# A change to a kernel

A Trainium2 kernel in raw Bass. Each change is traced through the code before it is run; then its result is given, and at the end why.

## The inputs

From the reference program:

~~~python
D_MODEL = 1024
BATCH = 1
SEQ = 512
DEPTH = 1
CHUNK = 64
MEM_LEN = 256
NORM_EPS = 1e-6
GN_EPS = 1e-5
LRU_W = 512
LRU_BLOCKS = 8
LRU_BW = LRU_W // LRU_BLOCKS
CONV_W = 4
LRU_C = 8.0
CA_HEADS = 8
CA_HD = 64
CA_PREV = 8
CA_BAND = (CA_PREV + 1) * CHUNK
REL_CLIP = 128
RET_HEADS = 8
RET_HD = 64
RET_VD = 64
DIFF_HEADS = 4
DIFF_HD = 64
DIFF_VD = 2 * DIFF_HD
Q_BLOCK = 128
MX_HEADS = 4
MX_HD = 128
N_GROUPS = 4
EXP_PER_GROUP = 8
N_EXPERTS = N_GROUPS * EXP_PER_GROUP
TOP_K = 2
D_EXPERT = 512
MOE_BLOCK = 256
N_BRANCH = 4
BRANCH_W = 512
SPLIT_WIDTHS = (
    LRU_W, LRU_W,
    CA_HEADS * CA_HD, CA_HEADS * CA_HD, CA_HEADS * CA_HD,
    RET_HEADS * RET_HD, RET_HEADS * RET_HD, RET_HEADS * RET_VD, RET_HEADS * RET_VD,
    DIFF_HEADS * 2 * DIFF_HD, DIFF_HEADS * 2 * DIFF_HD, DIFF_HEADS * DIFF_VD,
    N_BRANCH * D_MODEL,
)
IN_COLS = sum(SPLIT_WIDTHS)
kernel_name = "hybrid_lru_chunkattn_retention_diffattn_hmoe"
~~~

The reference program's inputs, by name, type and shape:

~~~text
x: float32 [1, 512, 1024]
mem: float32 [1, 256, 1024]
norm_mix: float32 [1, 1024]
w_in: float32 [1, 1024, 10240]
conv_w: float32 [1, 4, 512]
conv_b: float32 [1, 512]
lru_wa: float32 [1, 8, 64, 64]
lru_ba: float32 [1, 512]
lru_wx: float32 [1, 8, 64, 64]
lru_bx: float32 [1, 512]
lru_lambda: float32 [1, 512]
ca_rel_bias: float32 [1, 8, 257]
diff_lambda: float32 [1, 4, 64]
diff_subln: float32 [1, 128]
w_branch: float32 [1, 4, 512, 1024]
w_out: float32 [1, 1024, 1024]
norm_mem: float32 [1, 1024]
mem_norm: float32 [1024]
w_mq: float32 [1, 1024, 512]
w_mk: float32 [1, 1024, 512]
w_mv: float32 [1, 1024, 512]
w_mo: float32 [1, 512, 1024]
norm_ffn: float32 [1, 1024]
w_group: float32 [1, 1024, 4]
b_group: float32 [1, 4]
w_router: float32 [1, 1024, 32]
b_router: float32 [1, 32]
w1: float32 [1, 32, 1024, 512]
w3: float32 [1, 32, 1024, 512]
w2: float32 [1, 32, 512, 1024]
final_norm: float32 [1024]
~~~

## The kernel

This version passes the check below. Parts that the changes do not touch are left out, as marked.

~~~python
from contextlib import ExitStack
import numpy as np
import concourse.bass as bass
from concourse import mybir
F32 = mybir.dt.float32
F32R = mybir.dt.float32r
U32 = mybir.dt.uint32
I32 = mybir.dt.int32
ALU = mybir.AluOpType
ACT = mybir.ActivationFunctionType
AX_X = mybir.AxisListType.X
P = 128
D = 1024
N = 512
# ... lines 15 to 17 left out
T = N // P
BW = 512
KB = BW // P
HD = 64
# ... lines 22 to 24 left out
MX_HEADS = 4
GROUPS = 4
PER_GROUP = 8
EXPERTS = GROUPS * PER_GROUP
# ... lines 29 to 34 left out
NO_SLOT = 1 << 20
SLOTS = 2 * N
LOGITS = GROUPS + EXPERTS
BLOCKS = 8
# ... lines 39 to 41 left out
JOB_BLOCKS = EXPERTS * BLOCKS + 1
ROUTE_CONSTS = 3 * P + EXPERTS + 3 * JOB_BLOCKS + 2
# ... lines 44 to 46 left out
LIST = N + P
# ... lines 48 to 68 left out
class Steps:
    def __init__(self, eng, sem):
        self.eng, self.sem, self.n = eng, sem, 0
    def after(self, ins):
        self.n += 1
        ins.then_inc(self.sem, 1)
        self.eng.wait_ge(self.sem, self.n)
def trunk(nc, a, out):
    stack = ExitStack()
    with stack:
# ... lines 79 to 103 left out
        router_bias = rows[:, 0:LOGITS]
# ... lines 105 to 125 left out
        top = nc.sbuf_usable_end // 32 * 32
        cg = nc.alloc_sbuf_tensor_at("cg", [P, KB, N], F32, offset=top - T * BW * 4)
        mem_sb = nc.alloc_sbuf_tensor_at("mem_sb", [P, MEM // P, D], F32, offset=top - T * BW * 4)
        PIECES, PW = 6, KD * FF // 2
        DEPTH = 18
        PLACES = [10, 11, 0, 1, 2, 3, 12, 13, 14, 15, 4, 5, 6, 7, 8, 9, 16, 17]
        ring_at, beyond = hT_at, hT_at + DEPTH * PW * 4
# ... lines 133 to 150 left out
        class Area:
            def __init__(self, at, size):
                self.at, self.end = at, at + size
            def __call__(self, name, shape, dt=F32):
                size = 4
                for n in shape[1:]:
                    size *= n
                got = nc.alloc_sbuf_tensor_at(name, shape, dt, offset=self.at)
                self.at += -(-size // 32) * 32
# ... lines 160 to 166 stand in the diff
        h3T = [turned_area(f"h3T{b}", [P, KD, P]) for b in range(2)]
        squared, ffn_gain = scratch("squared", [P, D]), scratch("ffn_gain", [P, D])
        xn3 = [nc.alloc_sbuf_tensor_at(f"xn3_{b}", [P, D], F32, offset=ring_at + PW * 4 * 17 + D * 4 * b)
               for b in range(2)]
        rc = table_area("rc", [P, ROUTE_CONSTS])
        idx, idy = (table_area(n, [P, EXPERTS], U32) for n in ("idx", "idy"))
        idf, cnt = (table_area(n, [P, EXPERTS]) for n in ("idf", "cnt"))
        wsel, asg, destu = (table_area(n, [P, 2, T], dt) for n, dt in (("wsel", F32), ("asg", I32), ("destu", U32)))
        asg_no, gpad = table_area("asg_no", [P, 2, T]), table_area("gpad", [P, T, PER_GROUP])
        sums3 = table_area("sums3", [P, T])
        after_tables = table_area.at
        lg = table_area("lg", [P, T, LOGITS])
        w_rt = table_area("w_rt", [P, KD, LOGITS])
        fill = table_area("fill", [P, EXPERTS * LIST // P], I32)
        iota = rc[:, 2 * P:2 * P + EXPERTS]
        r0 = 2 * P + EXPERTS
        slot_no = rc[:, r0:r0 + P]
        r0 += P
        blk_thr, blk_at, blk_e = (rc[:, r0 + JOB_BLOCKS * i:r0 + JOB_BLOCKS * (i + 1)] for i in range(3))
        r0 += 3 * JOB_BLOCKS
        rank1, half_no = rc[:, r0:r0 + 1], rc[:, r0 + 1:r0 + 2]
        at_slot = work_area("at_slot", [P, 2 * T, P], F32R)
        before_ones = work_area("before_ones", [P, 2 * P], F32R)
# ... lines 190 to 205 stand in the diff
            if n < MIX_PIECES:
                return a["w_mix"][n].rearrange("(p k) n -> p k n", k=KD), CHUNK_W
            if n < OUT0:
# ... lines 209 to 220 left out
        def hi_weights(act, n):
            w = piece_of(n)[1]
            act.wait_ge(w_seen[n % 2], 16 * (n // 2 + 1))
            nc.scalar.copy(w_hi[n % 2][:, 0:w], w_raw[n % 2][:, 0:w]).then_inc(w_himade, 1)
        def lo_weights(dve, n):
            w = piece_of(n)[1]
            dve.wait_ge(w_himade, n + 1)
            nc.vector.tensor_tensor(w_lo[n % 2][:, 0:w], w_raw[n % 2][:, 0:w], w_hi[n % 2][:, 0:w].bitcast(F32),
                                    ALU.subtract).then_inc(w_split, 1)
        with ExitStack() as c:
# ... lines 231 to 257 left out
            o_m = [nc.alloc_sbuf_tensor_at(f"m_oT{j}", [P, MX_HEADS, N], F32R, offset=(m_at + 8192, v_at)[j])
                   for j in range(2)]
            p_m = [nc.alloc_sbuf_tensor_at(f"m_p{i}", [P, MEM], F32, offset=v_at + 8192 + 1024 * i) for i in range(3)]
            assert nc.sbuf_base <= table_area.end - 8 * KB_
# ... lines 262 to 267 left out
            over_head, gn_eps = sbuf(c, "c_over", [P, P]), sbuf(c, "c_eps", [P, 1])
            nmax_d, rsum_d = (sbuf(c, "d_" + n, [P, 2, U_D]) for n in ("nmax", "rsum"))
            coef, ms = (sbuf(c, "d_" + n, [P, U_D]) for n in ("coef", "ms"))
# ... lines 271 to 278 stand in the diff
            ps_tb, ps_ob, ps_yb = pa[2:4], pa[4], pa[4:6]
            ps_t, ps_o = pa[2], pa[3:5]
            ps_r, ps_i = pa[0:2], pa[2:4]
            ps_w = [pa[0:4], [pz[0], pz[1], pa[4], pa[5]]]
# ... lines 283 to 292 left out
            d_in, d_s, d_min, d_exp, d_at, d_t, d_pT, d_pv, d_o, d_v, d_sq, d_y, d_tp, d_hi, d_lo, d_lam, d_le = (
                sem("d_" + n) for n in ("in", "s", "min", "exp", "at", "t", "pT", "pv", "o", "var", "sqrt", "y", "tp",
# ... lines 295 to 298 left out
            x1_ss, x1_ms, x1_sq, x1_xn, x1_tp, x1_hi, x1_lo = (
                sem("x1_" + n) for n in ("ss", "ms", "sq", "xn", "tp", "hi", "lo"))
            mm_ss, mm_ms, mm_sq, mm_xn, mm_tp, mm_hi, mm_lo = (
                sem("mm_" + n) for n in ("ss", "ms", "sq", "xn", "tp", "hi", "lo"))
            x2_ss, x2_ms, x2_sq, x2_xn, x2_tp, x2_hi, x2_lo = (
                sem("x2_" + n) for n in ("ss", "ms", "sq", "xn", "tp", "hi", "lo"))
            e_s, e_mx, e_exp, e_nrm, e_t, e_pT, e_o, e_ohi, e_olo, e_mm, e_x = (
                sem("m_" + n) for n in ("s", "mx", "exp", "nrm", "t", "pT", "o", "ohi", "olo", "mm", "x"))
            r_c, r_ta, r_tb, r_ea, r_ed, r_lg, r_fl, r_fw, r_gm, r_ex, r_hot, r_pc, r_at, r_it, r_idx = (
                sem("r_" + n) for n in ("in", "turned_a", "turned_b", "h3_act", "h3_dve", "logits", "filled", "list",
# ... lines 309 to 311 left out
            s_dve = sem("mix_dve")
# ... lines 313 to 329 left out
            def finished(eng, n):
                if n < MIX_PIECES:
                    eng.wait_ge(z_mm, 2 * n + 2)
                elif n < OUT0:
                    eng.wait_ge(g_unit, n - MIX_PIECES + 1)
                elif n < MEM0:
# ... lines 336 to 341 stand in the diff
                elif place < 6:
                    eng.wait_ge(w_split, PIECES_ALL)
                elif place < 10 or place == 16:
                    eng.wait_ge(e_mm, 2 * T)
# ... lines 346 to 349 left out
                elif place < 16:
                    eng.wait_ge(e_o, MX_HEADS)
                else:
                    eng.wait_ge(r_tb, T)
# ... lines 354 to 392 left out
            def _(pool):
# ... lines 394 to 431 left out
                nc.gpsimd.memset(fill[:], NO_SLOT).then_inc(r_fl, 1)
                pool.wait_ge(r_fl, 1)
                pool.dma_start(list_dram.rearrange("(q s) o -> q (s o)", q=P), fill[:]).then_inc(r_fw, 16)
                pool.dma_start(ffn_gain[:], bass.AP(a["rows"].tensor, ROWS, [[0, P], [1, D]])).then_inc(r_c, 16)
                pool.dma_start(w_rt[:], a["w_route"].rearrange("(p k) n -> p k n", k=KD)).then_inc(r_c, 16)
# ... lines 437 to 452 stand in the diff
                pool.wait_ge(m_in, 16)
                pool.wait_ge(x_back, 16 * T)
            @block.tensor
            def _(pe):
                def passes(k, w, at):
                    hi, lo = w_hi[w][:, at:at + P], w_lo[w][:, at:at + P]
                    return (hT_hi[:, k, :], hi), (hT_hi[:, k, :], lo), (hT_lo[:, k, :], hi)
                def mix_beat(n, q):
# ... lines 461 to 465 left out
                    if n // 2 in TOK:
                        at = (2 * j + half) * P
# ... lines 468 to 481 left out
                def unit_beat(u, q):
# ... lines 483 to 504 left out
                    for k in range(KB):
                        o = (KD + k) * P
                        hi, lo = w_hi[b][:, o:o + P], w_lo[b][:, o:o + P]
# ... lines 508 to 519 left out
                def step_b(s):
                    if s < U_B // 2:
                        k, t = divmod(s, T)
                        wait_over(pe, b_min, 2 * s)
                        for e in range(2):
                            lo = e * HD
# ... lines 526 to 549 left out
                def step_c(s):
# ... lines 551 to 560 left out
                    if 0 <= k < U_C:
                        if s == 0:
                            pe.wait_ge(b_pT, U_B)
                        for j in (2 * r, 2 * r + 1):
                            wait_over(pe, c_p, 2 * (k * T + j) - 2)
                            for e in range(2):
                                lo = e * HD
# ... lines 568 to 642 left out
                def mem_beat(c_, q):
# ... lines 644 to 651 left out
                    for k in range(half * 4, half * 4 + 4):
# ... lines 653 to 655 left out
                        at = j * P
# ... lines 657 to 683 left out
                def values(h):
# ... lines 685 to 691 left out
                    for m in range(MT):
                        last = nc.tensor.matmul(pz[h % 2][:], vm[:, m, h * P:(h + 1) * P], pT_m[h][:, m, :],
                                                start=(m == 0), stop=(m == MT - 1))
                    last.then_inc(e_o, 1)
                def rows_turned_3(t):
                    pe.wait_ge(x2_xn, T + t + 1)
                    wait_over(pe, r_ea, t)
                    wait_over(pe, r_ed, t)
                    for k in range(KD):
                        last = nc.tensor.transpose(pa[4 + k // 4][:, k % 4 * P:(k % 4 + 1) * P], xn3[t % 2][:, k::KD],
                                                   ident[:])
                        if k % 4 == 3:
                            last.then_inc((r_ta, r_tb)[k // 4], 1)
# ... lines 705 to 714 stand in the diff
                norm_turn(x1_tp, xn, T, x1_xn, x1_lo, range(KD))
                for n in range(MIX_PIECES):
                    for q in range(4):
# ... lines 718 to 777 left out
                for g in range(2 * T):
                    t, half = divmod(g, 2)
                    wait_over(pe, e_x, g - 3)
                    for k in range(KB):
# ... lines 782 to 785 left out
                        at = k % 2 * D + half * BW
                        wh, wl = (w[k // 2][:, at:at + BW] for w in (w_hi, w_lo))
                        for m, (x, w) in enumerate(((0, wh), (0, wl), (1, wh))):
                            last = nc.tensor.matmul(pa[g % 4][:], o_m[x][:, k, t * P:(t + 1) * P], w,
                                                    start=(k == 0 and m == 0), stop=(k == KB - 1 and m == 2))
# ... lines 791 to 819 stand in the diff
                def hi_part(n):
                    if n < PIECES_ALL:
                        if n >= 2:
                            finished(act, n - 2)
                        hi_weights(act, n)
                def empty(n):
# ... lines 826 to 829 left out
                    else:
                        nc.scalar.copy(dst, src).then_inc(z_act, 1)
                def y_hi(s_tp, s_hi, at, k):
                    act.wait_ge(s_tp, k + 1)
                    nc.scalar.copy(zR[:, at + k, :], ps_y[:]).then_inc(s_hi, 1)
                def step_b(s):
                    if s < U_B // 2:
                        k, t = divmod(s, T)
                        w = (t + 1) * P
                        for e in range(2):
                            p, at = p_b[2 * (s % 2) + e][:, 0:w], (2 * k + e) * T + t
                            act.wait_ge(b_min, 2 * s + e + 1)
                            nc.scalar.activation(p, p, ACT.Exp, scale=-1.0, bias=nmax_b[:, at:at + 1],
                                                 accum_out=rsum_b[:, at:at + 1]).then_inc(b_exp, 1)
                    k, r = divmod(s - 6, T)
                    if r == 0 and 0 <= k < KB:
                        act.wait_ge(b_pv, 2 * T * (k + 1))
                        nc.scalar.copy(zR[:, BQ0 + k, :], ps_yb[k % 2][:]).then_inc(b_hi, 1)
                    if s < U_B // 2:
# ... lines 849 to 851 left out
                        for e in range(2):
                            p, at = p_b[2 * (s % 2) + e][:, 0:w], (2 * k + e) * T + t
                            nc.scalar.activation(p, p, ACT.Copy, scale=rsum_b[:, at:at + 1]).then_inc(b_nrm, 1)
                def step_c(s):
                    k, r = divmod(s - 4, 2)
                    if r == 0 and 0 <= k < KB:
                        act.wait_ge(c_y, k + 1)
                        nc.scalar.copy(zR[:, CQ0 + k, :], tg[k % 2][:]).then_inc(c_hi, 1)
# ... lines 860 to 890 left out
                def decay_terms():
                    nc.scalar.activation(sp_lam[:, 0, :], lru_lam, ACT.Abs).then_inc(l_e, 1)
                    act.wait_ge(l_e, 1)
                    nc.scalar.activation(sp_lam[:, 1, :], sp_lam[:, 0, :], ACT.Exp, scale=-1.0).then_inc(l_e, 1)
                    act.wait_ge(d_lam, 1)
                    nc.scalar.activation(lam[:, 0:2], lam[:, 0:2], ACT.Exp).then_inc(d_le, 1)
# ... lines 897 to 915 left out
                def lru_hi(t):
                    act.wait_ge(l_y, t + 1)
                    nc.scalar.copy(ya_hi[:, t, :], tr[:, t, :]).then_inc(l_hi, 1)
                def merged_hi(i):
                    act.wait_ge(g_sum, 2 * KD + i + 1)
                    nc.scalar.copy(m_hi[:, i, :], macc[:, i, :]).then_inc(g_hi, 1)
                def tanh(u):
# ... lines 923 to 927 left out
                    nc.scalar.activation(tg[u % 2][:], pz[0][:], ACT.Tanh, scale=0.5).then_inc(g_tanh, 1)
# ... lines 929 to 941 left out
                def mem_empty(c_):
                    act.wait_ge(z_mm, 2 * (MIX_PIECES + c_) + 1)
                    dst, src = mem_out(c_, 0)
                    nc.scalar.copy(dst, src).then_inc(z_act, 1)
# ... lines 946 to 950 left out
                def values_hi(h):
                    act.wait_ge(e_o, h + 1)
                    nc.scalar.copy(o_m[0][:, h, :], pz[h % 2][:]).then_inc(e_ohi, 1)
# ... lines 954 to 1041 left out
                def h3_in(t):
                    act.wait_ge(r_ta, t + 1)
                    wait_over(act, r_lg, t - 1)
                    nc.scalar.copy(h3T[t % 2][:, 0:4, :], pa[4][:].rearrange("p (k n) -> p k n", k=4)).then_inc(r_ea, 1)
                for t in range(T):
                    act.wait_ge(e_x, 2 * t + 2)
                    wait_over(act, x2_ss, (T + t) * (t > 0))
                    nc.scalar.activation(squared[:], x_sb[:, t, :], ACT.Square, accum_out=sums3[:, t:t + 1]
                                         ).then_inc(x2_ss, 1)
                    act.wait_ge(x2_ms, T + t + 1)
                    nc.scalar.activation(sums3[:, t:t + 1], sums3[:, t:t + 1], ACT.Sqrt).then_inc(x2_sq, 1)
                    if t:
                        h3_in(t - 1)
# ... lines 1055 to 1065 stand in the diff
                do = Steps(dve, s_dve)
                def lo_part(n):
                    if n < PIECES_ALL:
# ... lines 1069 to 1076 left out
                def y_lo(s_hi, s_lo, at, k):
                    dve.wait_ge(s_hi, k + 1)
                    nc.vector.tensor_tensor(zR[:, at + KB + k, :], ps_y[:], zR[:, at + k, :].bitcast(F32),
                                            ALU.subtract).then_inc(s_lo, 1)
                def step_b(s):
# ... lines 1082 to 1106 left out
                    if r == 0 and 0 <= k < KB:
                        dve.wait_ge(b_hi, k + 1)
                        nc.vector.tensor_tensor(zR[:, BK0 + k, :], ps_yb[k % 2][:], zR[:, BQ0 + k, :].bitcast(F32),
                                                ALU.subtract).then_inc(b_lo, 1)
# ... lines 1111 to 1129 left out
                def step_c(s):
                    k, r = divmod(s - 4, 2)
                    if r == 0 and 0 <= k < KB:
                        dve.wait_ge(c_hi, k + 1)
                        nc.vector.tensor_tensor(zR[:, CK0 + k, :], tg[k % 2][:], zR[:, CQ0 + k, :].bitcast(F32),
                                                ALU.subtract).then_inc(c_lo, 1)
# ... lines 1136 to 1160 left out
                def finish_d(h):
# ... lines 1162 to 1167 left out
                    nc.vector.tensor_tensor(o, o, subln.unsqueeze(1).to_broadcast(wide), ALU.mult).then_inc(d_y, 1)
                def step_d(s):
# ... lines 1170 to 1197 left out
                    if r == 0 and 0 <= h < DIFF_HEADS:
# ... lines 1199 to 1202 left out
                        nc.vector.tensor_tensor(o_d[h % 2][:], ps_o[h % 2][:].rearrange("p (t e) -> p t e", t=T),
                                                rs.unsqueeze(2).to_broadcast([P, T, P]), ALU.mult).then_inc(d_o, 1)
# ... lines 1205 to 1211 left out
                def lambdas():
                    for i in range(2):
                        ins = nc.vector.tensor_tensor_reduce(lamt[:], lam_vecs[:, 2 * i * HD:(2 * i + 1) * HD],
# ... lines 1215 to 1218 left out
                    ins.then_inc(d_lam, 1)
# ... lines 1220 to 1241 left out
                def convolve(t):
# ... lines 1243 to 1248 left out
                    for j in (2, 1, 0):
                        sh = 3 - j
                        ins = nc.vector.scalar_tensor_tensor(xc[:, t, sh:N], ax[:, t, 0:N - sh],
# ... lines 1252 to 1255 left out
                    ins.then_inc(l_xc, 1)
# ... lines 1257 to 1322 left out
                def step_m(s):
# ... lines 1324 to 1334 left out
                    if 0 <= s - 2 < U_M and (s - 2) % T == T - 1:
                        h = (s - 2) // T
                        dve.wait_ge(e_t, h * T + T)
                        for m in range(MT):
                            nc.vector.tensor_copy(pT_m[h][:, m, :], pa[2 + 2 * (h % 2) + m][:]).then_inc(e_pT, 1)
# ... lines 1340 to 1442 left out
                for h in range(MX_HEADS):
                    values_lo(h)
                def h3_in(t):
                    dve.wait_ge(r_tb, t + 1)
                    wait_over(dve, r_lg, t - 1)
                    nc.vector.tensor_copy(h3T[t % 2][:, 4:8, :], pa[5][:].rearrange("p (k n) -> p k n", k=4)
                                          ).then_inc(r_ed, 1)
# ... lines 1450 to 1455 stand in the diff
                        dve.wait_ge(e_mm, g + 1)
                        xh = x_sb[:, t, half * BW:(half + 1) * BW]
                        nc.vector.tensor_tensor(xh, pa[g % 4][:], xh, ALU.add).then_inc(e_x, 1)
                    if t:
                        h3_in(t - 1)
# ... lines 1461 to 1465 left out
                    if t > 1:
                        dve.wait_ge(r_tb, t - 1)
# ... lines 1468 to 1542 stand in the diff
            tn, h3 = act_area("tn", [FIRST, FF]), act_area("h3", [FIRST, FF])
            hd = [act_area(f"hd{b}", [FIRST, FF]) for b in range(2)]
            yoo = act_area("yoo", [P, FF])
            yo = [out_area(f"yo{b}", [P, FF]) for b in range(2)]
            xo = out_area("xo", [FIRST, D])
            ibl, ibx, iby = (few(n, [P, 1], U32) for n in ("ibl", "ibx", "iby"))
            ib2, e_of_job, gap, ss = (few(n, [P, k]) for n, k in (("ib2", 1), ("e_of_job", 1), ("gap", 1), ("f_ss", T)))
            idx2, idy2 = (few(n, [P, EXPERTS], U32) for n in ("idx2", "idy2"))
# ... lines 1551 to 1576 left out
            f_ld = [[sem(f"f_ld{ch}{t}") for t in range(T)] for ch in range(2)]
# ... lines 1578 to 1632 left out
            def _(sp):
# ... lines 1634 to 1667 left out
                for t in range(T):
                    for ch in range(2):
                        r = ch * N + t * P
                        sp.dma_start(y_of(t, ch), ys_dram[r:r + P, :]).then_inc(f_ld[ch][t], 16)
# ... lines 1672 to 1676 left out
            def _(pool):
# ... lines 1678 to 1698 left out
                for ch in range(2):
                    for t in range(T):
                        pool.indirect_dma_start(list_dram, bass.IndirectOffsetOnAxis(destu[:, ch, t:t + 1], 0),
                                                asg[:, ch, t:t + 1], None).then_inc(s_scattered, 16)
# ... lines 1703 to 1813 left out
            def _(act):
                def rows_in(q):
                    act.wait_ge(s_tx, q + 1)
                    consumed(act, q - 2, W3B)
                    nc.scalar.copy(xT[q % 2][:], ps_x[:]).then_inc(s_xT, 1)
                def hidden_in(q):
                    act.wait_ge(s_ht, q + 1)
                    consumed(act, q - 2, W2B)
                    nc.scalar.copy(hT[q % 2][:], ps_h[:]).then_inc(s_hT, 1)
                def halves(q):
# ... lines 1824 to 1827 left out
                    nc.scalar.copy(h3[:], ps_u[q % 2][FIRST:P, :]).then_inc(s_h3, 1)
                def y_copy(q):
                    consumed(act, q, W2B)
                    wait(act, s_ys[q % 2], 16 * (q // 2))
                    nc.scalar.copy(yo[q % 2][:], ps_y[q % 2][:]).then_inc(s_yo, 1)
# ... lines 1833 to 1847 left out
                with act.If(n > 0):
                    with act.Fori(0, n) as r:
                        act.wait_ge(o_tx, r + 1)
                        nc.scalar.copy(xT[0][:], ps_x[:]).then_inc(o_xT, 1)
                        act.wait_ge(o_up, r + 1)
                        nc.scalar.activation(tn[:], ps_u[0][0:FIRST, :], ACT.Tanh, scale=0.5).then_inc(o_tn, 1)
                        nc.scalar.copy(h3[:], ps_u[0][FIRST:P, :]).then_inc(o_h3, 1)
                        act.wait_ge(o_ht, r + 1)
                        nc.scalar.copy(hT[0][:], ps_h[:]).then_inc(o_hT, 1)
                        act.wait_ge(o_dn, r + 1)
                        nc.scalar.copy(yoo[:], ps_y[0][:]).then_inc(o_yo, 1)
# ... lines 1859 to 1863 left out
                    nc.scalar.activation(junk, x_sb[:, t, :], ACT.Square, accum_out=ss[:, t:t + 1]).then_inc(f_ss, 1)
                    act.wait_ge(f_ms, t + 1)
                    nc.scalar.activation(ss[:, t:t + 1], ss[:, t:t + 1], ACT.Sqrt).then_inc(f_sq, 1)
# ... lines 1867 to 1872 stand in the diff
                        cnt[:, experts].unsqueeze(2).to_broadcast([P, experts.stop - experts.start, BLOCKS]),
                        blk_thr[:, blocks].rearrange("p (e b) -> p e b", b=BLOCKS), ALU.is_gt))
                over(slice(0, FREE_BLOCKS), slice(FIXED, EXPERTS))
                over(slice(FREE_BLOCKS + 1, JOB_BLOCKS), slice(0, FIXED))
                av, none = act_b[:], act_b[:, FREE_BLOCKS:FREE_BLOCKS + 1]
                do.after(nc.vector.tensor_reduce(none, act_b[:, 0:FREE_BLOCKS], AX_X, ALU.add))
                do.after(nc.vector.tensor_scalar(none, none, 0.0, None, ALU.is_equal))
                do.after(nc.vector.tensor_tensor_scan(rank[:], ones_b[:], av, 0.0, ALU.mult, ALU.add))
                do.after(nc.vector.tensor_scalar(jobs[:, 2:3], rank[:, JOB_BLOCKS - 1:JOB_BLOCKS], -1.0, None, ALU.add))
                do.after(nc.vector.tensor_tensor(rank[:], rank[:], av, ALU.mult))
                do.after(nc.vector.tensor_scalar(av, rank[:], 1.0, None, ALU.is_equal))
                do.after(nc.vector.tensor_tensor_reduce(av, av, blk_e, 1.0, 0.0, ALU.mult, ALU.add, e_of_job[:]))
                do.after(nc.vector.tensor_scalar(rank[:], rank[:], rank1, None, ALU.is_equal))
# ... lines 1886 to 1903 left out
                nc.vector.tensor_tensor(idx2[:], idf[:], here[:], ALU.add).then_inc(s_swap, 1)
# ... lines 1905 to 1914 left out
                def job_ids(r):
                    dve.wait_ge(s_lst, r * 32 + 32)
                    nc.vector.tensor_scalar(iby[:], ibl[:], 2.0, half_no, ALU.mult, ALU.add).then_inc(s_ids, 1)
# ... lines 1918 to 1944 left out
                for t in range(T):
                    for ch in range(2):
                        dve.wait_ge(f_ld[ch][t], 16)
                        ins = nc.vector.scalar_tensor_tensor(x_sb[:, t, :], y_of(t, ch), wsel[:, ch, t:t + 1],
# ... lines 1949 to 1951 left out
                    ins.then_inc(f_x, 1)
# ... lines 1953 to 1979 left out
        np.tile(np.arange(EXPERTS, dtype=np.float32), (P, 1)),
# ... lines 1981 to 1994 left out
def laid_out(i):
    w_in = i["w_in"][0]
    at = [512 * n for n in range(13)]
# ... lines 1998 to 2041 left out
~~~

## The check

Each version is built for the chip and then run in the instruction-level simulator with its race detector on. The run must end, and the outputs must be finite and agree with the reference within bounds. A version can fail by a data race, a semaphore race, a deadlock, NaN or inf, wrong values, a read of memory that it has not written, or a refusal by the build. The simulator fills memory that was never written with NaN and refuses most reads of bytes that still belong to an earlier tile.

## Change 1, to the kernel above

~~~diff
--- before.py
+++ after.py
@@ -160,7 +160,7 @@
                 assert self.at <= self.end, (name, self.at, self.end)
                 return got
         KB_ = 1024
-        rows_area, turned_area, work_area, table_area = (
+        work_area, turned_area, rows_area, table_area = (
             Area(beyond + 8 * KB_ * j, 8 * KB_) for j in range(4))
         scratch = Area(top - 8 * KB_, 8 * KB_)
         xs = [rows_area(f"xs{b}", [FIRST, D]) for b in range(2)]
@@ -190,16 +190,6 @@
         hot = work_area("hot", [P, 2, T, EXPERTS])
         hot_id = work_area("hot_id", [P, 2, T, EXPERTS], F32R)
         junk_r = work_area("r_junk", [P, 2, T, EXPERTS])
-        choice = Area(beyond + 8 * KB_, 4 * KB_)
-        sel = choice("sel", [P, T, PER_GROUP])
-        top_r = choice("r_top", [P, 2, T, PER_GROUP])
-        topi = choice("topi", [P, 2, T, PER_GROUP], U32)
-        topf = choice("topf", [P, 2, T, PER_GROUP])
-        oh = choice("oh", [P, T, GROUPS])
-        sm = choice("r_small", [P, 8, T])
-        e_of, dest = choice("e_of", [P, 2, T]), choice("dest", [P, 2, T])
-        hot2, pos = choice("hot2", [P, T, EXPERTS], F32R), choice("pos", [P, T, EXPERTS])
-        second = choice("second", [P, EXPERTS])
         w_seen, w_himade, w_split = [sem(f"s_raw{b}") for b in range(2)], sem("s_hi"), sem("s_split")
         s_x_in = [sem(f"x_in{t}") for t in range(T)]
         def piece_of(n):
@@ -271,8 +261,17 @@
             lam, lamt = sbuf(c, "d_lam", [P, 4]), sbuf(c, "d_lamt", [P, HD])
             sums, sums_m, sums2 = (sbuf(c, n, [P, T]) for n in ("sums", "sums_m", "sums2"))
             nmax_m, rsum_m = (sbuf(c, "m_" + n, [P, MX_HEADS * T]) for n in ("nmax", "rsum"))
-            job_area = Area(-(-nc.sbuf_base // 32) * 32, scratch.end - 8 * KB_ - (-(-nc.sbuf_base // 32) * 32))
-            act_b, rank, ones_b = (job_area(n, [P, JOB_BLOCKS]) for n in ("act_b", "rank", "ones_b"))
+            after_stats = -(-nc.sbuf_base // 32) * 32
+            choice = Area(after_stats, scratch.end - 8 * KB_ - after_stats)
+            sel = choice("sel", [P, T, PER_GROUP])
+            top_r = choice("r_top", [P, 2, T, PER_GROUP])
+            topi = choice("topi", [P, 2, T, PER_GROUP], U32)
+            topf = choice("topf", [P, 2, T, PER_GROUP])
+            oh = choice("oh", [P, T, GROUPS])
+            sm = choice("r_small", [P, 8, T])
+            e_of, dest = choice("e_of", [P, 2, T]), choice("dest", [P, 2, T])
+            hot2 = choice("hot2", [P, T, EXPERTS], F32R)
+            second = choice("second", [P, EXPERTS])
             pz = [psum(c, f"pz{j}") for j in range(2)]
             pa = [psum(c, f"pa{j}") for j in range(6)]
             ps_s, ps_c, ps_y = pa[0:2], pa[0:4], pa[5]
@@ -336,6 +335,8 @@
                     eng.wait_ge(o_mm, T * (n - OUT0 + 1))
                 else:
                     eng.wait_ge(z_mm, 2 * (MIX_PIECES + n - MEM0) + 2)
+            ROUTED, PLACED = ((0, 1), (1, T - 1), (T - 1, T)), ((0, T - 1), (T - 1, T))
+            SLOT_ORDER = [(ch, t) for lo, hi in PLACED for ch in range(2) for t in range(lo, hi)]
             def place_free(eng, place):
                 if place < 4:
                     eng.wait_ge(z_mm, 2 * (MIX_PIECES + Q1) + 2)
@@ -437,16 +438,15 @@
                 pool.dma_start(rc[:], a["route_consts"]).then_inc(r_c, 16)
                 pool.dma_start(asg[:], a["asg_ids"]).then_inc(r_c, 16)
                 nc.gpsimd.memset(gpad[:], -3e38).then_inc(r_fl, 1)
-                nc.gpsimd.memset(ones_b[:], 1.0).then_inc(r_fl, 1)
-                pool.wait_ge(e_o, MX_HEADS)
+                pool.wait_ge(e_mm, 2 * T)
                 for b in range(2):
                     nc.gpsimd.memset(xs[b][:], 0.0).then_inc(r_fl, 1)
-                pool.wait_ge(r_fl, 5)
+                pool.wait_ge(r_fl, 4)
                 pool.wait_ge(r_fw, 16)
-                pool.wait_ge(r_idx, 1)
                 pool.reg_mov(last_x, N - 1)
                 for b in range(2):
                     pool.wait_ge(s_xw[b], 16 * T // 2)
+                pool.wait_ge(r_idx, 1)
                 for q in range(2):
                     pool.indirect_dma_start(xs[q][:], None, xn_dram, bass.IndirectOffsetOnAxis(idx[0:FIRST, q:q + 1], 0),
                                             bounds_check=last_x, oob_is_err=False).then_inc(s_xs[q], 16)
@@ -705,10 +705,11 @@
                 def logits(t):
                     if t == 0:
                         pe.wait_ge(r_c, 64)
-                    pe.wait_ge(r_ea, t + 1)
-                    pe.wait_ge(r_ed, t + 1)
+                    pe.wait_ge(r_ea, t + 1 + (t == T - 1))
+                    if t < T - 1:
+                        pe.wait_ge(r_ed, t + 1)
                     for k in range(KD):
-                        last = nc.tensor.matmul(pz[0][:, t * LOGITS:(t + 1) * LOGITS], h3T[t % 2][:, k, :], w_rt[:, k, :],
+                        last = nc.tensor.matmul(pz[0 < t < T - 1][:, t * LOGITS:(t + 1) * LOGITS], h3T[t % 2][:, k, :], w_rt[:, k, :],
                                                 start=(k == 0), stop=(k == KD - 1))
                     last.then_inc(r_lg, 1)
                 pe.wait_ge(s_ident, 16)
@@ -791,29 +792,31 @@
                     last.then_inc(e_mm, 1)
                     if g == 3:
                         rows_turned_3(0)
+                    if g == 4:
+                        logits(0)
                     if g == 5:
                         rows_turned_3(1)
-                        logits(0)
                 rows_turned_3(2)
                 logits(1)
                 logits(2)
                 rows_turned_3(3)
                 logits(3)
-                pe.wait_ge(r_hot, 1)
-                for t in range(T):
-                    o = pa[0][:, t * EXPERTS:(t + 1) * EXPERTS]
-                    for q in range(t):
-                        nc.tensor.matmul(o, before_ones[:, P:2 * P], hot2[:, q, :], start=(q == 0), stop=False)
-                    nc.tensor.matmul(o, before_ones[:, 0:P], hot2[:, t, :], start=(t == 0), stop=True)
-                for t in range(T):
-                    last = nc.tensor.matmul(pa[1][:, 0:EXPERTS], before_ones[:, P:2 * P], hot2[:, t, :],
-                                            start=(t == 0), stop=(t == T - 1))
+                for b, (lo, hi) in enumerate(PLACED):
+                    pe.wait_ge(r_hot, b + 2)
+                    for t in range(lo, hi):
+                        o = pa[3 * b][:, t * EXPERTS:(t + 1) * EXPERTS]
+                        for q in range(t):
+                            nc.tensor.matmul(o, before_ones[:, P:2 * P], hot2[:, q, :], start=(q == 0), stop=False)
+                        last = nc.tensor.matmul(o, before_ones[:, 0:P], hot2[:, t, :], start=(t == 0), stop=True)
+                    last.then_inc(r_pc, 1)
+                    for t in range(lo, hi):
+                        last = nc.tensor.matmul(pa[1][:, 0:EXPERTS], before_ones[:, P:2 * P], hot2[:, t, :],
+                                                start=(t == 0), stop=(t == T - 1))
                 last.then_inc(r_pc, 1)
-                for n in range(2 * T):
-                    ch, t = divmod(n, T)
-                    pe.wait_ge(r_at, n + 1)
-                    last = nc.tensor.matmul(pa[2][:, 0:EXPERTS], at_slot[:, n, :], hot_id[:, ch, t, :],
-                                            start=(n == 0), stop=(n == 2 * T - 1))
+                for i, (ch, t) in enumerate(SLOT_ORDER):
+                    pe.wait_ge(r_at, i + 1)
+                    last = nc.tensor.matmul(pa[2][:, 0:EXPERTS], at_slot[:, ch * T + t, :], hot_id[:, ch, t, :],
+                                            start=(i == 0), stop=(i == 2 * T - 1))
                 last.then_inc(r_it, 1)
             @block.scalar
             def _(act):
@@ -1055,11 +1058,13 @@
                     act.wait_ge(x2_xn, T + t + 1)
                     act.dma_start(xn_dram[t * P:(t + 1) * P, :], xn3[t % 2][:]).then_inc(s_xw[t % 2], 16)
                 h3_in(T - 1)
-                act.wait_ge(r_gm, 1)
+                act.wait_ge(r_tb, T)
+                nc.scalar.copy(h3T[(T - 1) % 2][:, 4:8, :], pa[5][:].rearrange("p (k n) -> p k n", k=4)).then_inc(r_ea, 1)
+                act.wait_ge(r_gm, len(ROUTED))
                 for t in range(T):
                     nc.scalar.activation(junk_r[:, 0, t, 0:GROUPS], lg[:, t, 0:GROUPS], ACT.Exp,
                                          bias=sm[:, 0, t:t + 1], accum_out=sm[:, 1, t:t + 1]).then_inc(r_ex, 1)
-                act.wait_ge(r_gm, 2)
+                act.wait_ge(r_gm, len(ROUTED) + 1)
                 nc.scalar.activation(sm[:, 3, :], sm[:, 2, :], ACT.Exp).then_inc(r_ex, 1)
             @block.vector
             def _(dve):
@@ -1450,6 +1455,59 @@
                 dve.wait_ge(r_c, 64)
                 do.after(nc.vector.tensor_copy(asg_no[:], asg[:]))
                 do.after(nc.vector.tensor_scalar(asg_no[:], asg_no[:], 1.0, None, ALU.add))
+                do.after(nc.vector.tensor_copy(before_ones[:], rc[:, 0:2 * P]))
+                dve.wait_ge(r_fl, 2)
+                def routed(b):
+                    lo, hi = ROUTED[b]
+                    n, s = hi - lo, slice(lo, hi)
+                    dve.wait_ge(r_lg, hi)
+                    do.after(nc.vector.tensor_tensor(
+                        lg[:, s, :], pz[b % 2][:, lo * LOGITS:hi * LOGITS].rearrange("p (t n) -> p t n", t=n),
+                        router_bias.unsqueeze(1).to_broadcast([P, n, LOGITS]), ALU.add))
+                    do.after(nc.vector.tensor_copy(gpad[:, s, 0:GROUPS], lg[:, s, 0:GROUPS]))
+                    for t in range(lo, hi):
+                        do.after(nc.vector.max(top_r[:, 0, t, :], gpad[:, t, :]))
+                        do.after(nc.vector.max_index(topi[:, 0, t, :], top_r[:, 0, t, :], gpad[:, t, :]))
+                    nc.vector.tensor_scalar(sm[:, 0, s], top_r[:, 0, s, 0], -1.0, None, ALU.mult).then_inc(r_gm, 1)
+                    do.after(nc.vector.tensor_copy(topf[:, 0, s, :], topi[:, 0, s, :]))
+                    do.after(nc.vector.tensor_tensor(
+                        oh[:, s, :], iota[:, 0:GROUPS].unsqueeze(1).to_broadcast([P, n, GROUPS]),
+                        topf[:, 0, s, 0:1].to_broadcast([P, n, GROUPS]), ALU.is_equal))
+                    prod = junk_r[:, 1, s, :].rearrange("p t (g e) -> p t g e", g=GROUPS)
+                    do.after(nc.vector.tensor_tensor(
+                        prod, lg[:, s, GROUPS:LOGITS].rearrange("p t (g e) -> p t g e", g=GROUPS),
+                        oh[:, s, :].unsqueeze(3).to_broadcast([P, n, GROUPS, PER_GROUP]), ALU.mult))
+                    do.after(nc.vector.tensor_reduce(sel[:, s, :], prod.rearrange("p t g e -> p t e g"), AX_X, ALU.add))
+                    for t in range(lo, hi):
+                        do.after(nc.vector.max(top_r[:, 1, t, :], sel[:, t, :]))
+                        do.after(nc.vector.max_index(topi[:, 1, t, :], top_r[:, 1, t, :], sel[:, t, :]))
+                    do.after(nc.vector.tensor_copy(topf[:, 1, s, :], topi[:, 1, s, :]))
+                    for ch in range(2):
+                        do.after(nc.vector.scalar_tensor_tensor(e_of[:, ch, s], topf[:, 0, s, 0], float(PER_GROUP),
+                                                                topf[:, 1, s, ch], ALU.mult, ALU.add))
+                    for ch in range(2):
+                        ins = nc.vector.tensor_tensor(hot[:, ch, s, :],
+                                                      iota.unsqueeze(1).to_broadcast([P, n, EXPERTS]),
+                                                      e_of[:, ch, s].unsqueeze(2).to_broadcast([P, n, EXPERTS]),
+                                                      ALU.is_equal)
+                        do.after(ins)
+                    nc.vector.tensor_tensor(hot2[:, s, :], hot[:, 0, s, :], hot[:, 1, s, :], ALU.add
+                                            ).then_inc(r_hot, 1)
+                    do.after(nc.vector.tensor_tensor(hot_id[:, :, s, :], hot[:, :, s, :],
+                                                     asg_no[:, :, s].unsqueeze(3).to_broadcast([P, 2, n, EXPERTS]),
+                                                     ALU.mult))
+                def placed(b):
+                    lo, hi = PLACED[b]
+                    s = slice(lo, hi)
+                    at = pa[3 * b][:, lo * EXPERTS:hi * EXPERTS].rearrange("p (t e) -> p t e", t=hi - lo)
+                    dve.wait_ge(r_pc, b + 1)
+                    for ch in range(2):
+                        do.after(nc.vector.tensor_tensor(junk_r[:, ch, s, :], hot[:, ch, s, :], at, ALU.mult))
+                        do.after(nc.vector.tensor_reduce(dest[:, ch, s], junk_r[:, ch, s, :], AX_X, ALU.add))
+                    for ch in range(2):
+                        for t in range(lo, hi):
+                            nc.vector.tensor_scalar(at_slot[:, ch * T + t, :], slot_no, dest[:, ch, t:t + 1], None,
+                                                    ALU.is_equal).then_inc(r_at, 1)
                 for t in range(T):
                     for half in range(2):
                         g = 2 * t + half
@@ -1468,75 +1526,39 @@
                         dve.wait_ge(s_xw[t % 2], 16)
                     nc.vector.scalar_tensor_tensor(xn3[t % 2][:], x_sb[:, t, :], sums3[:, t:t + 1], ffn_gain[:],
                                                    ALU.mult, ALU.mult).then_inc(x2_xn, 1)
-                do.after(nc.vector.tensor_copy(before_ones[:], rc[:, 0:2 * P]))
-                h3_in(T - 1)
-                dve.wait_ge(r_fl, 5)
-                dve.wait_ge(r_lg, T)
-                bias_r = router_bias.unsqueeze(1).to_broadcast([P, T, LOGITS])
-                do.after(nc.vector.tensor_tensor(lg[:], pz[0][:, 0:T * LOGITS].rearrange("p (t n) -> p t n", t=T),
-                                                 bias_r, ALU.add))
-                do.after(nc.vector.tensor_copy(gpad[:, :, 0:GROUPS], lg[:, :, 0:GROUPS]))
-                for t in range(T):
-                    do.after(nc.vector.max(top_r[:, 0, t, :], gpad[:, t, :]))
-                    do.after(nc.vector.max_index(topi[:, 0, t, :], top_r[:, 0, t, :], gpad[:, t, :]))
-                nc.vector.tensor_scalar(sm[:, 0, :], top_r[:, 0, :, 0], -1.0, None, ALU.mult).then_inc(r_gm, 1)
-                do.after(nc.vector.tensor_copy(topf[:, 0, :, :], topi[:, 0, :, :]))
-                do.after(nc.vector.tensor_tensor(oh[:], iota[:, 0:GROUPS].unsqueeze(1).to_broadcast([P, T, GROUPS]),
-                                                 topf[:, 0, :, 0:1].to_broadcast([P, T, GROUPS]), ALU.is_equal))
-                prod = junk_r[:, 1, :, :].rearrange("p t (g e) -> p t g e", g=GROUPS)
-                do.after(nc.vector.tensor_tensor(prod, lg[:, :, GROUPS:LOGITS].rearrange(
-                    "p t (g e) -> p t g e", g=GROUPS), oh[:].unsqueeze(3).to_broadcast(
-                    [P, T, GROUPS, PER_GROUP]), ALU.mult))
-                do.after(nc.vector.tensor_reduce(sel[:], prod.rearrange("p t g e -> p t e g"), AX_X, ALU.add))
-                for t in range(T):
-                    do.after(nc.vector.max(top_r[:, 1, t, :], sel[:, t, :]))
-                    do.after(nc.vector.max_index(topi[:, 1, t, :], top_r[:, 1, t, :], sel[:, t, :]))
-                do.after(nc.vector.tensor_copy(topf[:, 1, :, :], topi[:, 1, :, :]))
-                nc.vector.tensor_tensor(sm[:, 2, :], top_r[:, 1, :, 1], top_r[:, 1, :, 0], ALU.subtract
-                                        ).then_inc(r_gm, 1)
-                for ch in range(2):
-                    do.after(nc.vector.scalar_tensor_tensor(e_of[:, ch, :], topf[:, 0, :, 0], float(PER_GROUP),
-                                                            topf[:, 1, :, ch], ALU.mult, ALU.add))
-                    do.after(nc.vector.tensor_tensor(hot[:, ch, :, :],
-                                                     iota.unsqueeze(1).to_broadcast([P, T, EXPERTS]),
-                                                     e_of[:, ch, :].unsqueeze(2).to_broadcast([P, T, EXPERTS]),
-                                                     ALU.is_equal))
-                nc.vector.tensor_tensor(hot2[:], hot[:, 0, :, :], hot[:, 1, :, :], ALU.add
-                                        ).then_inc(r_hot, 1)
-                do.after(nc.vector.tensor_tensor(hot_id[:], hot[:],
-                                                 asg_no[:].unsqueeze(3).to_broadcast([P, 2, T, EXPERTS]),
-                                                 ALU.mult))
+                    if t == T - 2:
+                        routed(0)
+                routed(1)
+                routed(2)
+                for b in range(len(PLACED)):
+                    placed(b)
+                dve.wait_ge(r_it, 1)
+                do.after(nc.vector.tensor_scalar(idf[:], pa[2][:, 0:EXPERTS], 0.0, float(NO_SLOT + 1),
+                                                 ALU.is_equal, ALU.mult))
+                do.after(nc.vector.scalar_tensor_tensor(idf[:], pa[2][:, 0:EXPERTS], -1.0, idf[:],
+                                                        ALU.add, ALU.add))
+                do.after(nc.vector.tensor_scalar(second[:], idf[:], float(N), -float(N), ALU.is_ge, ALU.mult))
+                nc.vector.tensor_tensor(idx[:], idf[:], second[:], ALU.add).then_inc(r_idx, 1)
+                do.after(nc.vector.tensor_tensor(sm[:, 2, :], top_r[:, 1, :, 1], top_r[:, 1, :, 0], ALU.subtract))
+                do.after(nc.vector.tensor_scalar(idy[:], idf[:], 2.0, half_no, ALU.mult, ALU.add))
+                nc.vector.scalar_tensor_tensor(dest[:], e_of[:], float(LIST), dest[:], ALU.mult, ALU.add
+                                               ).then_inc(r_gm, 1)
+                dve.wait_ge(r_gm, len(ROUTED) + 1)
+                do.after(nc.vector.tensor_copy(destu[:], dest[:]))
+                dve.wait_ge(r_pc, len(PLACED) + 1)
+                do.after(nc.vector.tensor_copy(cnt[:], pa[1][:, 0:EXPERTS]))
                 dve.wait_ge(r_ex, T + 1)
                 do.after(nc.vector.tensor_scalar(sm[:, 4, :], sm[:, 3, :], 1.0, None, ALU.add))
                 do.after(nc.vector.tensor_tensor(sm[:, 4, :], sm[:, 4, :], sm[:, 1, :], ALU.mult))
                 do.after(nc.vector.reciprocal(sm[:, 4, :], sm[:, 4, :]))
                 do.after(nc.vector.tensor_scalar(wsel[:, 0, :], sm[:, 4, :], 0.5, None, ALU.mult))
                 do.after(nc.vector.tensor_tensor(wsel[:, 1, :], wsel[:, 0, :], sm[:, 3, :], ALU.mult))
-                dve.wait_ge(r_pc, 1)
-                do.after(nc.vector.tensor_copy(pos[:], pa[0][:, 0:T * EXPERTS].rearrange("p (t e) -> p t e", t=T)))
-                do.after(nc.vector.tensor_copy(cnt[:], pa[1][:, 0:EXPERTS]))
-                for ch in range(2):
-                    do.after(nc.vector.tensor_tensor(junk_r[:, ch, :, :], hot[:, ch, :, :], pos[:], ALU.mult))
-                    do.after(nc.vector.tensor_reduce(dest[:, ch, :], junk_r[:, ch, :, :], AX_X, ALU.add))
-                for n in range(2 * T):
-                    ch, t = divmod(n, T)
-                    nc.vector.tensor_scalar(at_slot[:, n, :], slot_no, dest[:, ch, t:t + 1], None, ALU.is_equal
-                                            ).then_inc(r_at, 1)
-                dve.wait_ge(r_at, 2 * T)
-                do.after(nc.vector.scalar_tensor_tensor(dest[:], e_of[:], float(LIST), dest[:], ALU.mult, ALU.add))
-                do.after(nc.vector.tensor_copy(destu[:], dest[:]))
-                dve.wait_ge(r_it, 1)
-                do.after(nc.vector.tensor_scalar(idf[:], pa[2][:, 0:EXPERTS], 0.0, float(NO_SLOT + 1),
-                                                 ALU.is_equal, ALU.mult))
-                do.after(nc.vector.scalar_tensor_tensor(idf[:], pa[2][:, 0:EXPERTS], -1.0, idf[:],
-                                                        ALU.add, ALU.add))
-                do.after(nc.vector.tensor_scalar(second[:], idf[:], float(N), -float(N), ALU.is_ge, ALU.mult))
-                do.after(nc.vector.tensor_tensor(idx[:], idf[:], second[:], ALU.add))
-                nc.vector.tensor_scalar(idy[:], idf[:], 2.0, half_no, ALU.mult, ALU.add).then_inc(r_idx, 1)
         mix.close()
         free_semaphores()
         with ExitStack() as c:
-            act_area, out_area = Area(beyond + 8 * KB_, 16 * KB_), Area(top - 8 * KB_, 8 * KB_)
+            act_area, out_area = Area(beyond, 16 * KB_), Area(top - 8 * KB_, 8 * KB_)
+            job_area = Area(after_stats, top - 8 * KB_ - after_stats)
+            act_b, rank, ones_b = (job_area(n, [P, JOB_BLOCKS]) for n in ("act_b", "rank", "ones_b"))
             few = Area(after_tables, table_area.end - after_tables)
             xT = [act_area(f"xT{b}", [P, KD * FIRST]) for b in range(2)]
             hT = [act_area(f"hidT{b}", [P, KF * FIRST]) for b in range(2)]
@@ -1867,6 +1889,7 @@
             @block.vector
             def _(dve):
                 do = Steps(dve, s_dve)
+                do.after(nc.vector.memset(ones_b[:], 1.0))
                 def over(blocks, experts):
                     do.after(nc.vector.tensor_tensor(
                         act_b[:, blocks].rearrange("p (e b) -> p e b", b=BLOCKS),
~~~

### Trace

1. The diff, hunk by hunk.
- Area order: `work_area` moves to `beyond`, `rows_area` to `beyond + 16 KB`; `turned_area` and `table_area` stay.
- `choice` leaves the upper half of `turned_area`; `pos` is dropped.
- `choice` now starts at `after_stats`, where `job_area` stood.
- New `ROUTED`, `PLACED`, `SLOT_ORDER`.
- Pool: the `ones_b` memset goes, `xs` waits on `e_mm` 2T, `r_fl` target 5 becomes 4, and the `r_idx` wait moves later.
- PE: `logits` waits and banks (`pz[0]`, `pz[1]`), and `logits(0)` at g == 4.
- PE: ranks in two batches (`pa[0]`, `pa[3]`), counts in `pa[1]`, slots in `pa[2]`; `r_hot`, `r_pc`, `r_at`.
- ACT: an extra `h3T` copy on `r_ea`, and `r_gm` targets 3 and 4.
- DVE: `routed`, `placed`, their calls and a reordered tail.
- Second phase: `act_area` at `beyond`, `job_area` rebuilt, `ones_b` memset on DVE.

2. Areas. `at_slot` takes 2·4·128·4 = 4096 bytes, `before_ones` 1024, and `hot`, `hot_id`, `junk_r` 1024 each: 8192, exactly the 8 KB of `work_area`. `xs` stays within its own area, whose order alone changed. `act_area` at `beyond` to +16 KB covers the work and turned areas, and avoids `xs` at +16 to +24 KB. `choice` totals 128 + 256·3 + 64 + 128 + 32 + 32 + 512 + 128 = 1792 bytes, less than the three 1028-byte job tiles (1056 padded, 3168 in all) that fitted there. Space is no problem.

3. Does the early write of `before_ones` hit live bytes at `beyond`? The removed pool code wrote `xs` at those bytes after `pool.wait_ge(e_o, MX_HEADS)`, so their former tenant ends by `e_o`. DVE runs `values_lo(h)` for every head before this copy; the body of `values_lo` is left out, so its wait cannot be quoted. No fault is shown. `xs` now waits for `e_mm` 8, later than `e_o`.

4. Pool counts. `fill` gives `r_fl` 1, `gpad` 2, the two `xs` memsets 3 and 4. `pool.wait_ge(r_fl, 4)` matches, and DVE's `wait_ge(r_fl, 2)` needs only work issued before the `e_mm` wait. There is no cycle: `gpad` does not depend on anything that DVE does after this wait. `r_c` reaches 64 from four DMAs.

5. `logits` and `h3T`. The DVE `h3_in` runs for t−1 = 0, 1, 2, so `r_ed` ends at 3; `rows_turned_3(3)` asks through `wait_over(pe, r_ed, 3)`. ACT gives `r_ea` 4 from `h3_in` and a fifth from the added copy. `logits(3)` waits `r_ea` 3 + 1 + 1 = 5, and the other trips wait t + 1 on both. The added copy follows `h3_in(3)`, whose `wait_over(act, r_lg, 2)` covers the reuse of `h3T[1]`; `act.wait_ge(r_tb, T)` orders it after the transpose into `pa[5]`. This adds up.

6. Could `logits(0)` at g == 4 hang? It needs `h3_in(0)`, which runs on ACT and DVE in their trip t = 1, after groups 2 and 3. Both are issued on PE before g == 4. It cannot wait on itself.

7. Banks of `logits`: t = 0 uses `pz[0]`, t = 1, 2 `pz[1]`, t = 3 `pz[0]`. Does `logits(3)` collide with the `routed(0)` read of `pz[0]`? `rows_turned_3(3)` precedes it and waits `x2_xn` T + 4; DVE issues that norm in trip 3, after `routed(0)`, whose bank read ended in `do.after`. The bank is free. `routed(1)` waits `r_lg` 3 and reads `pz[1]`, which PE no longer writes; `routed(2)` waits `r_lg` 4.

8. Rank batches. `r_hot` rises once per `routed`: batch 0 waits 2 and reads t = 0..2, batch 1 waits 3 and reads t = 3. Batch 0 writes `pa[0]` and batch 1 `pa[3]`, so the `placed(0)` reads of `pa[0]` do not meet the PE writes to `pa[3]`. The output group that last used `pa[3]` (g = 7) was added by DVE before `routed(1)`. The count group in `pa[1]` starts at t = 0, stops at t = 3, and is alone in its bank. The Trainium skill limits the danger of `first_mm` to groups sharing a bank and quadrant; within `pa[0]` each group finishes before the next starts.

9. `r_pc` gets 1, 2, then 3 on the final count matmul; DVE waits 1, 2 and `len(PLACED) + 1` = 3. `SLOT_ORDER` lists (0,0..2), (1,0..2), (0,3), (1,3), the order in which `placed` increments `r_at`, up to 8. PE reads `at_slot[:, ch * T + t, :]` under the same index. Before `dest` is overwritten, `r_it` implies that all eight slot writes completed.

10. `r_gm`: `routed(0..2)` give 3, and the `dest` instruction in the tail gives 4. ACT waits 3, then 4. `sm[:, 2, :]` is completed by `do.after` before the fourth increment. The exponent of `sm[:, 2, :]` is therefore ordered.

11. What does ACT do between those waits? It runs four times `nc.scalar.activation(junk_r[:, 0, t, 0:GROUPS], ...)`, each with `.then_inc(r_ex, 1)`. It writes columns 0 to 3 of `junk_r[:, 0, t]` for t = 0..3, starting once `r_gm` reaches 3, that is, during `routed(2)`.

12. DVE use of the same bytes: `prod` in `routed` is `junk_r[:, 1, s, :]`, a different half. But `placed(b)` loops `for ch in range(2)` and writes `junk_r[:, ch, s, :]`; at ch = 0 that is `junk_r[:, 0, 0:3, 0:32]` for b = 0 and `junk_r[:, 0, 3:4, 0:32]` for b = 1. These contain every byte that ACT writes, and `tensor_reduce` then reads them into `dest`.

13. Is there an ordering line? In the removed code `dve.wait_ge(r_ex, T + 1)` stood before the `junk_r[:, ch, :, :]` products. Now that wait stands after both `placed` calls, in the tail. The waits on the way are `r_pc` 1 and 2, increments of PE after `r_hot` 2 and 3. PE waits on nothing that follows the exponents: its last ACT dependence is `r_ea` 5, issued before ACT's `r_gm` wait. `r_ex` reaches nobody before `placed`. The other direction is open too: ACT's wait for `r_gm` 3 was met before `placed` began. So nothing orders ACT's four writes against DVE's write and reduce. The Trainium skill's overview calls the engines independent processors and unsynchronised access to the same memory a hazard.

14. Remaining places. `ones_b` is written by `do.after` on DVE before its scan, and `job_area` overlaps only `choice` tiles of the closed phase. `destu`, `wsel`, `idx`, `idy`, `cnt` are written under their names before the phase ends. `second` and `idf` go through `do.after` before their readers. Operands keep their earlier forms, and `hot2` and `hot_id` stay `F32R`.

15. Weighing: no printed line shows a deadlock, a space refusal or an unwritten read. The missing order on `junk_r[:, 0, ...]` between ACT's exponents and DVE's `placed` holds on every schedule, even if the exponents usually finish earlier and the values come out right. The forecast is that the race detector reports these two accesses.

Verdict before the run: it fails with a data race (chance of passing: 6 in 100).

### Result

The version failed with a data race.

~~~text
RaceCondition: Single-core race (core 0)
WRITE(r_junk_103) without proper synchronization with prior op WRITE(r_junk_103) which is Activation instruction #371, but this WRITE is only synchronized with Activation instructions through #370.
Prior Instruction I-5621 : ACT Activation wait:S[r_gmax]>=3 out=[dt.float32@r_junk_103_set:[[256, 128], [1, 4]], dt.float32@r_small_159_set+4:[[32, 128], [1, 1]]] in=[dt.float32@lg_96_set:[[144, 128], [1, 4]], dt.float32@r_small_159_set:[[32, 128], [1, 1]], 1, 0] func=ActivationFunctionType.Exp  update:S[r_gexp]++1
Current Instruction I-7300 : DVE TensorTensor wait:S[r_places]>=1 out=[dt.float32@r_junk_103_set:[[256, 128], [1, 96]]] in=[dt.float32@hot_101_set:[[256, 128], [1, 96]], dt.float32@pa0_set:[[512, 128], [1, 96]]] op=AluOpType.mult  update:S[mix_dve]++1
~~~

## Trying a fix

Steps 11 to 13 found it: I-5621 is the ACT exponent for t = 0, I-7300 the ch = 0 product of `placed(0)`, released by `r_pc` 1. The exponent output is never read, so a tile of its own removes the overlap without delaying `placed`.

~~~diff
--- before.py
+++ after.py
@@ -273,4 +273,5 @@
             hot2 = choice("hot2", [P, T, EXPERTS], F32R)
             second = choice("second", [P, EXPERTS])
+            exp_junk = choice("exp_junk", [P, T, GROUPS])
             pz = [psum(c, f"pz{j}") for j in range(2)]
             pa = [psum(c, f"pa{j}") for j in range(6)]
@@ -1063,5 +1064,5 @@
                 act.wait_ge(r_gm, len(ROUTED))
                 for t in range(T):
-                    nc.scalar.activation(junk_r[:, 0, t, 0:GROUPS], lg[:, t, 0:GROUPS], ACT.Exp,
+                    nc.scalar.activation(exp_junk[:, t, :], lg[:, t, 0:GROUPS], ACT.Exp,
                                          bias=sm[:, 0, t:t + 1], accum_out=sm[:, 1, t:t + 1]).then_inc(r_ex, 1)
                 act.wait_ge(r_gm, len(ROUTED) + 1)
~~~

All four exponents leave `junk_r`, which only DVE then touches. `choice` grows from 1792 to 1856 bytes, below the 3168 that fitted there. No semaphore count changes, and `r_ex` 5 still guards `sm`. The later `rank` tile covers the new bytes, but DVE has waited for `r_ex` 5 by then. The remaining risk is a fault after `placed(0)` that the first stop hid, such as one in the second phase's moved areas; passing is likely. Chance of passing: 86 in 100.

The patched version passed the check.

The pass confirms that the exponents' shared output was the fault that stopped the run, and that the added tile fits; the patched version was not run on a chip. The patch cures the fault: both accesses now have their own bytes. It adds no wait and gives up only 64 bytes of `choice`. DVE could instead wait for `r_ex` at `T` before `placed(0)`; `T + 1` there would deadlock, since the fifth exponent needs the later `r_gm`.

## Why change 1 failed

The deciding rule is from the overview of the Trainium skill: engines run independently, and unsynchronised access to the same memory is a hazard. Before the change, `dve.wait_ge(r_ex, T + 1)` stood ahead of the products. A chip could be harmed too: an exponent landing between the product and `tensor_reduce` would corrupt `dest`.

The trace in hindsight. Steps 11 to 13 decided the case.

Step 8 is loose: "batch 1 waits 3 and reads t = 3". Its rank matmuls for t = 3 also read `hot2[:, q, :]` for q = 0, 1, 2. They are covered by `r_hot` 3, so nothing follows from it.

Step 1 has a false place: `choice = Area(beyond + 8 * KB_, 4 * KB_)` was the lower half of `turned_area`, the bytes of `h3T[0]`, not the upper half. Step 14's "Operands keep their earlier forms" is too broad: the products in `placed` now take the ranks from PSUM, `pa[3 * b]`, where the removed code took them from the SBUF copy `pos`. Each has only that one PSUM input, so neither slip changes the verdict.

Recounted and sound: 8192 bytes of `work_area`, 1792 for `choice` before the patch, 3168 for the job tiles, `r_ea` 5, `r_pc` 3, `r_gm` 4.

Step 3 rested on the left-out body of `values_lo`. Under this check, the pass of the patched version bears out the conclusions of steps 2 to 10 and 14; the patch alters nothing they rest on except 64 more bytes in `choice`.

To carry over. When a change moves a cross-engine wait later or splits work into batches, list every buffer that the wait protected, including throwaway outputs of `accum_out` instructions, and check each access now ahead of it.
